# A change to a kernel

A Trainium2 kernel in raw Bass for eight cores. Each change is traced through the code before it is run; then its result is given, and at the end why.

## The inputs

From the reference program:

~~~python
D_MODEL = 1024
BATCH = 1
SEQ = 512
DEPTH = 1
MEM_LEN = 256
EPS = 1e-6
ROPE_THETA = 10000.0
HG_HEADS = 4
HG_DK = 128
HG_DV = 128
HG_WIDTH = HG_HEADS * HG_DK
HG_CHUNK = 64
DSA_HEADS = 8
DSA_Q_LORA = 256
DSA_KV_LORA = 128
DSA_NOPE = 64
DSA_ROPE = 32
DSA_VDIM = 64
DSA_WIDTH = DSA_HEADS * DSA_VDIM
IDX_HEADS = 8
IDX_DIM = 64
TOPK_MAX = 256
Q_BLOCK = 128
MEM_HEADS = 4
MEM_DH = 128
MEM_WIDTH = MEM_HEADS * MEM_DH
D_FF = 4 * D_MODEL
N_BRANCH = 3
IN_SPLITS = (HG_WIDTH, HG_WIDTH, HG_WIDTH, HG_WIDTH,
             DSA_Q_LORA, DSA_KV_LORA, DSA_ROPE, IDX_DIM, IDX_HEADS,
             MEM_WIDTH,
             N_BRANCH * D_MODEL)
IN_WIDTH = sum(IN_SPLITS)
kernel_name = 'hybrid_hgrn2_dsa_memxattn_block'
_drawn_inputs = setup_inputs
def setup_inputs(seed: int = 0) -> dict:
    key = jax.random.key(seed)
    ks = jax.random.split(key, 32)
    f32 = jnp.float32
    def nrm(k, shape, fan_in):
        return jax.random.normal(k, shape, f32) * fan_in ** -0.5
    def gain(k, shape):
        return 1.0 + 0.05 * jax.random.normal(k, shape, f32)
    L = DEPTH
    return {
        'x': jax.random.normal(ks[0], (BATCH, SEQ, D_MODEL), f32),
        'mem': jax.random.normal(ks[1], (BATCH, MEM_LEN, D_MODEL), f32),
        'attn_norm_w': gain(ks[2], (L, D_MODEL)),
        'w_in': nrm(ks[3], (L, D_MODEL, IN_WIDTH), D_MODEL),
        'hgrn_lower_bounds': 0.5 * jax.random.normal(ks[4], (L + 1, HG_WIDTH), f32),
        'hgrn_out_norm_w': gain(ks[5], (L, HG_WIDTH)),
        'dsa_q_norm_w': gain(ks[6], (L, DSA_Q_LORA)),
        'dsa_kv_norm_w': gain(ks[7], (L, DSA_KV_LORA)),
        'dsa_kidx_norm_w': gain(ks[8], (L, IDX_DIM)),
        'dsa_w_uq': nrm(ks[9], (L, DSA_Q_LORA, DSA_HEADS, DSA_NOPE), DSA_Q_LORA),
        'dsa_w_qr': nrm(ks[10], (L, DSA_Q_LORA, DSA_HEADS, DSA_ROPE), DSA_Q_LORA),
        'dsa_w_uk': nrm(ks[11], (L, DSA_HEADS, DSA_NOPE, DSA_KV_LORA), DSA_NOPE),
        'dsa_w_uv': nrm(ks[12], (L, DSA_HEADS, DSA_KV_LORA, DSA_VDIM), DSA_KV_LORA),
        'dsa_w_qidx': nrm(ks[13], (L, DSA_Q_LORA, IDX_HEADS, IDX_DIM), DSA_Q_LORA),
        'mem_norm_w': gain(ks[14], (L, D_MODEL)),
        'w_mem_kv': nrm(ks[15], (L, D_MODEL, 2 * MEM_WIDTH), D_MODEL),
        'w_br_hgrn': nrm(ks[16], (L, HG_WIDTH, D_MODEL), HG_WIDTH),
        'w_br_dsa': nrm(ks[17], (L, DSA_WIDTH, D_MODEL), DSA_WIDTH),
        'w_br_mem': nrm(ks[18], (L, MEM_WIDTH, D_MODEL), MEM_WIDTH),
        'w_out': nrm(ks[19], (L, D_MODEL, D_MODEL), D_MODEL),
        'mlp_norm_w': gain(ks[20], (L, D_MODEL)),
        'w_mlp_up': nrm(ks[21], (L, D_MODEL, D_FF), D_MODEL),
        'w_mlp_down': nrm(ks[22], (L, D_FF, D_MODEL), D_FF),
        'final_norm_w': gain(ks[23], (D_MODEL,)),
    }
def setup_inputs(seed=0):
    import zlib
    import numpy as np
    out = dict(_drawn_inputs(seed))
    spreads = {}
    factors = {'hgrn_out_norm_w': 15.557,
     'dsa_q_norm_w': 3.111,
     'dsa_kv_norm_w': 5.195,
     'dsa_kidx_norm_w': 3.577,
     'mem_norm_w': 8.0,
     'mlp_norm_w': 3.957}
    for name, (base, spread) in spreads.items():
        noise = np.random.default_rng([zlib.crc32(name.encode()), seed]).standard_normal(out[name].shape)
        drawn = base * np.exp(spread * noise) if base else spread * noise
        out[name] = __import__('jax').numpy.asarray(drawn.astype(out[name].dtype))
    for name, factor in factors.items():
        out[name] = (out[name] * factor).astype(out[name].dtype)
    return out
~~~

## The kernel

This version passes the check below. Parts that the changes do not touch are left out, as marked.

~~~python
from contextlib import ExitStack
import numpy as np
from concourse import mybir
CORES = 8
P = 128
D = 1024
T = 512
M = 256
Q = T // CORES
KT, TT, MT = D // P, T // P, M // P
EPS = 1e-6
H = 4
HP = H // 2
LEVELS = [32, 16, 8, 4, 2, 1]
NL = len(LEVELS)
DH = 8
JH = DH // 2
NOPE, ROPE, VD, LAT, QL, IDX = 64, 32, 64, 128, 256, 64
# ... lines 19 to 21 left out
SM = QL + DH + LAT + QK
# ... lines 23 to 26 left out
MEM_SCALE = P ** -0.5
NEG = -1.0e30
TAKEN = -3.0e38
GROUPS = 4
N = 512
V_ATTN, V_MEM, V_MLP, V_LB = 0, KT, 2 * KT, 3 * KT
V_Q, V_KV, V_HG = V_LB + 2 * H, V_LB + 2 * H + QL // P, V_LB + 2 * H + QL // P + 1
N_COLS = V_HG + H
N_PROJ = 2 * JH * (QK + NOPE)
UNIT = 2048
PE_ORDER = ([("hf", 0, 0), ("hf", 0, 1), ("sm", 0, 0), ("sm", 0, 1), ("gate", 2, 0), ("gate", 2, 1), ("ms",),
# ... lines 38 to 40 left out
            [("sc", j) for j in range(JH)] +
            [("mrs",), ("hv", 0, 0), ("gate", 0, 3), ("hqg", 0), ("hv", 0, 1), ("hqg", 1)] +
# ... lines 43 to 50 stand in the diff
             ("PT", 3), ("pv", 2), ("ocT",), ("pv", 3), ("br", 2), ("br", 1)] +
            [("out",), ("up", 0), ("hss",)] +
            [s for g in range(1, GROUPS) for s in (("up", g), ("uT", g - 1))] +
            [("down", 0), ("fin",), ("uT", GROUPS - 1)] + [("down", g) for g in range(1, GROUPS)] + [("yss",)])
UNITS_OF = {"sm": 1, "hf": 1, "proj": 2, "km": 1, "vm": 1, "mq": 2, "hqg": 1, "hv": 1, "gate": 1, "br": 2,
            "out": 4, "up": 4, "down": 4}
# ... lines 57 to 64 stand in the diff
BY_HALVES = (("br", 1), ("out",))
# ... lines 66 to 72 stand in the diff
SAME_BANK = {("rs",): ("ms",)}
def banks_of(step):
    name, at = step[0], step[1:]
    if name in SPREAD_OVER_TWO:
        return [(name, t) for t in range(SPREAD_OVER_TWO[name])] if not any(at) else []
    if step in WITHIN:
        return WITHIN[step]
    if step in BY_HALVES:
        return [step + (side,) for side in SIDES]
    if name in ("hf", "km"):
        return [(name, 2 * at[0] + at[1])]
    if name in IN_PARTS:
# ... lines 85 to 92 stand in the diff
    if name in SPREAD_OVER_TWO:
        return max(i for i, step in enumerate(PE_ORDER) if step[0] == name)
    if name in ("pv", "down"):
        return max(i for i, step in enumerate(PE_ORDER) if step[0] == name)
# ... lines 97 to 103 left out
    for at, step in enumerate(PE_ORDER):
        for n, key in enumerate(banks_of(step)):
# ... lines 106 to 112 left out
def last_bank(step):
    name, at = step[0], step[1:]
# ... lines 115 to 121 stand in the diff
        return (name, 2 * at[0] + 1)
    if name in IN_PARTS:
        return step[:-1] if at[-1] == PARTS - 1 else None
    return banks_of(step)[-1]
def unit_table():
    units, first, counted = [], {}, 0
    for step in PE_ORDER:
        if step[0] in IN_SIDES and step[2] == 1:
# ... lines 130 to 134 left out
        first[step] = len(units)
        count = UNITS_OF.get(step[0], 0)
# ... lines 137 to 142 stand in the diff
    return units, first
def last_step(step):
# ... lines 145 to 147 left out
    for n, (step, _, signal) in enumerate(units):
        if step[0] in ("hf", "km"):
            halves += [(n, 0, ("full", banks_of(step)[0])), (n, 1, signal)]
        elif step[0] in SPLIT:
# ... lines 152 to 154 left out
def hybrid_block(nc, x, xown, mem, stream, w_uk, wuv, const, rope_k, rope_q, levmask, mask, cols, rows, final_rows, out):
    f32, r32 = mybir.dt.float32, mybir.dt.float32r
    ALU, ACT, AX = mybir.AluOpType, mybir.ActivationFunctionType, mybir.AxisListType
    TURN = bank_turns()
    UNITS, FIRST = unit_table()
    HALVES = split_table(UNITS)
    top = [-(-nc.sbuf_base // 32) * 32]
    def region(size):
        at = top[0]
        top[0] += -(-size // 32) * 32
        return at
    def place(name, shape, at=None, dt=f32):
        size = int(np.prod(shape[1:])) * 4
        return nc.alloc_sbuf_tensor_at(name, shape, dt, offset=region(size) if at is None else at)
    RING_AT = [region(UNIT * 4) for _ in range(SLOTS)]
    HI_AT = region(UNIT * 4)
# ... lines 171 to 180 stand in the diff
    col = place("col", [P, N_COLS])
    stat = place("stat", [P, 192])
# ... lines 183 to 186 left out
    XS_AT = region(16384)
# ... lines 188 to 192 left out
    uT = place("uT", [P, GROUPS, N], XS_AT)
# ... lines 194 to 199 left out
    V_AT = region(8192)
    v = place("v", [P, TT, H * P], V_AT)
    w_hi += [place(f"w_hi{2 + n}", [P, UNIT // 2], V_AT + n * UNIT * 2, r32) for n in range(2)]
    MH_AT, ML_AT, KV_AT, FREE_AT = XH_AT, XH_AT + 8192, XL_AT, XL_AT + 8192
    mn_hi = place("mn_hi", [P, KT, M], MH_AT, r32)
    mn_lo = place("mn_lo", [P, KT, M], ML_AT, r32)
    lev = place("lev", [P, NL, H * Q], KV_AT)
# ... lines 207 to 220 left out
    mqT = place("mqT", [P, HP * P], TMP2_AT)
    oc = place("oc", [P, HP * P], TMP1_AT)
    ocT = place("ocT", [P, HP * P], TMP2_AT)
    QX_AT = region(6656)
    cq = place("cq", [Q, QL], QX_AT)
    qi = place("qi", [P, JH, IDX], QX_AT + 2560)
# ... lines 227 to 240 stand in the diff
    final_row = place("final_row", [Q + 1, N], RELU_AT + 2048)
    WORK_AT, BIAS_AT = region(2048), region(2048)
    work = place("work", [P, T], WORK_AT)
    res = place("res", [P, N], WORK_AT)
    x_rb = place("x_rb", [P, T], BIAS_AT)
    bias = place("bias", [P, T], BIAS_AT)
    obT = place("obT", [P, JH, Q], BIAS_AT)
    GLA_AT, HG_AT = region(8192), region(5120)
# ... lines 249 to 251 left out
    S = place("S", [P, H * P], GLA_AT)
    qT = place("qT", [P, H * Q], GLA_AT + 2048)
    qd = place("qd", [P, H * Q], GLA_AT + 3072)
# ... lines 255 to 261 stand in the diff
    hg = place("hg", [P, HP * P], HG_AT + 3072)
    oa = place("oa", [P, HP * P], HG_AT + 3072)
    oaT = place("oaT", [P, HP * P], HG_AT + 4096)
    h1 = place("h1", [P, N], HG_AT)
    hT = place("hT", [P, N], HG_AT + 2048)
    GATE_AT = region(6 * N * 4)
    junk_act = place("junk_act", [P, QL], GATE_AT)
    gate = {br: place(f"gate{br}", [P, N], GATE_AT + n * N * 4) for n, br in enumerate((2, 0, 1))}
    levk = place("levk", [P, NL, H * Q], GATE_AT + 6144)
    merged = place("merged", [P, N], GATE_AT + 6144)
    gated = place("gated", [P, N], GATE_AT + 8192)
    mgT = place("mgT", [P, N], GATE_AT + 10240)
    if top[0] > nc.sbuf_top:
        raise ValueError(f"{top[0] - nc.sbuf_top} bytes too many")
    after_vm = (("full", ("vm", MT - 1)), ("vm", 1, 1))
# ... lines 277 to 283 stand in the diff
    early = [(None, GATE_AT + 2 * N * 4, None, ("hv", 1, 1))]
    places = [(None, at, None, None) for at in RING_AT] + extra + early
    slots = [place(f"slot{n}", [P, UNIT], spot[1]) for n, spot in enumerate(places)]
# ... lines 287 to 290 left out
    slot_of, before = [], []
    for n, (step, _, signal) in enumerate(UNITS):
# ... lines 293 to 302 left out
    ident, fold = cst[:, 0:P], cst[:, P:2 * P]
    st = [0]
    def stats(n):
        st[0] += n
        return stat[:, st[0] - n:st[0]]
    one, tick = stats(1), stats(1)
# ... lines 309 to 313 left out
    o_ms, o_rs = stats(HP), stats(HP)
    newton = stats(12)
    lbx = stats(6 * H)
    c0, c1, c2, c3 = stats(H), stats(H), stats(H), stats(H)
    w_raw, w_idx = stats(DH), stats(JH)
    m_max, m_nb, m_sum, m_inv = stats(HP), stats(HP), stats(HP), stats(HP)
# ... lines 320 to 326 stand in the diff
    def half(h, per):
        return slice(Q * (h // per), Q * (h // per) + Q)
    ctx = ExitStack()
    with ctx:
        bank = [ctx.enter_context(nc.psum_tensor(f"bank{n}", [P, N], f32)) for n in range(BANKS)]
        def sem(name):
            return ctx.enter_context(nc.semaphore(name))
        bank_full = [sem(f"bank_full{n}") for n in range(BANKS)]
        bank_taken = [sem(f"bank_taken{n}") for n in range(BANKS)]
        slot_in = [sem(f"slot_in{s}") for s in range(len(slots))]
        unit_used, half_used, first_hi_made, first_lo_made, hi_made, sm_lo_made, split_done = (
            sem("unit_used"), sem("half_used"), sem("first_hi_made"), sem("first_lo_made"), sem("hi_made"),
            sem("sm_lo_made"), sem("split_done"))
# ... lines 340 to 347 stand in the diff
            sem("one_set"), sem("x_lo_made"), sem("x_squared"), sem("x_summed"), sem("x_rstd"))
        m_squared, m_added, m_summed, m_rstd, mn_lo_made = (
            sem("m_squared"), sem("m_added"), sem("m_summed"), sem("m_rstd"), sem("mn_lo_made"))
        lb_diff, lb_exp, lb_ready = sem("lb_diff"), sem("lb_exp"), sem("lb_ready")
        s_squared, s_mean, s_rstd = sem("s_squared"), sem("s_mean"), sem("s_rstd")
        lat_normed, keys_roped, cq_normed = sem("lat_normed"), sem("keys_roped"), sem("cq_normed")
        q_roped, relu_used = sem("q_roped"), sem("relu_used")
        f_ready, log_f_ready, summed, decayed, kd_ready = (
            sem("f_ready"), sem("log_f_ready"), sem("summed"), sem("decayed"), sem("kd_ready"))
        lev_diff, lev_exp, lev_ready, A_ready, qd_ready = (
            sem("lev_diff"), sem("lev_exp"), sem("lev_ready"), sem("A_ready"), sem("qd_ready"))
# ... lines 359 to 368 stand in the diff
        def taken(e, key):
            n, _, _, after = TURN[key]
            e.wait_ge(bank_taken[n], after)
# ... lines 372 to 386 left out
        def first_parts(k0, k1):
            cs = slice(k0 * 2 * P, k1 * 2 * P)
            return slots[slot_of[0]][:, cs], w_hi01[:, cs], w_lo[slot_of[0]][:, cs]
        def bank_of(key):
            return bank[TURN[key][0]]
        def take(instruction, key):
            instruction.then_inc(bank_taken[TURN[key][0]], 1)
        block = ctx.enter_context(nc.Block())
        @block.sync
        def _(sp):
            def load(n):
                s = slot_of[n]
                if before[n]:
# ... lines 400 to 406 stand in the diff
                if kind == "x":
                    sp.dma_start(xr[:, k0:k1, :],
                                 x[:, k0 * T:k1 * T].rearrange("p (k t) -> p k t", t=T)).then_inc(front_in[c], 16)
                else:
                    cs = slice(k0 * 2 * P, k1 * 2 * P)
                    sp.dma_start(slots[slot_of[0]][:, cs], stream[0][:, cs]).then_inc(front_in[c], 16)
            for n in range(1, len(UNITS)):
                step, at, _ = UNITS[n]
                if step == ("sm", 0, 0):
                    sp.dma_start(slots[slot_of[n]][:, 0:2 * SM], stream[n][:, 0:2 * SM]).then_inc(first_half_in, 16)
                if step == ("sm", 1, 0):
                    sp.dma_start(ident, const).then_inc(ident_in, 16)
                if at == 0 and step == ("proj",):
                    sp.dma_start(row[:], rows).then_inc(rows_in, 16)
                    sp.dma_start(rk[:], rope_k.rearrange("p (t c) -> p t c", t=TT)).then_inc(rows_in, 16)
                if step == ("gate", 0, 0):
# ... lines 423 to 440 stand in the diff
        def _(pool):
            count = [0]
            def link(instruction):
                count[0] += 1
                instruction.then_inc(pool_step, 1)
                pool.wait_ge(pool_step, count[0])
            halves_split = [3]
            def split(count):
                for n in range(halves_split[0], halves_split[0] + count):
                    whole, hi, lo = half_parts(n)
                    pool.wait_ge(hi_made, n - 1)
                    pool.tensor_tensor(lo, whole, hi.bitcast(f32), ALU.subtract).then_inc(split_done, 1)
                halves_split[0] += count
# ... lines 454 to 495 left out
        def _(pe):
            def free(key):
                n, _, before_, _ = TURN[key]
                if before_:
                    pe.wait_ge(bank_taken[n], before_)
            def filled(instruction, key):
                instruction.then_inc(bank_full[TURN[key][0]], 1)
            def weights(step, n):
                at = FIRST[step] + n
                pe.wait_ge(slot_in[slot_of[at]], 16 * turn_of[at])
                return slots[slot_of[at]]
# ... lines 507 to 512 left out
            def done_with(instruction, step, n):
                tell(instruction, UNITS[FIRST[step] + n][2])
# ... lines 515 to 526 left out
            def packed(step, key, lhs, width, at=0, ks=2, units=None, first=0, total=None, ready=(), ahead={}):
                units = UNITS_OF[step[0]] if units is None else units
                total = units * ks if total is None else total
                for n in range(units):
                    if n in ahead:
                        ahead[n]()
                    if n in ready:
                        taken(pe, ready[n])
                    w = weights(step, n)
                    for kk in range(ks):
                        kx = first + n * ks + kk
                        for side in range(2):
                            ws = (kk * 2 + side) * width
                            last = pe.matmul(bank_of(key)[side * Q:(side + 1) * Q, at:at + width], lhs(n * ks + kk),
                                             w[:, ws:ws + width], start=kx == 0, stop=kx == total - 1)
                    done_with(last, step, n)
# ... lines 543 to 567 left out
            def of_rows(tile, n):
                c, h = ROWS_OF_HALVES[n] % 4, ROWS_OF_HALVES[n] // 4
                return tile[:, c * P + h * Q:c * P + h * Q + Q]
# ... lines 571 to 593 left out
            for step in PE_ORDER:
# ... lines 595 to 749 left out
                elif name == "kdT":
# ... lines 751 to 764 stand in the diff
                        taken(pe, ("hv", t))
                    free(step)
                    for h in range(H):
                        hs = slice(h * P, (h + 1) * P)
# ... lines 769 to 771 left out
                    filled(last, step)
# ... lines 773 to 787 stand in the diff
                elif name == "br":
# ... lines 789 to 826 left out
                elif name == "up":
                    if at[0] == 0:
                        taken(pe, ("hT", "left"))
# ... lines 830 to 841 stand in the diff
                    free(step)
                    for side in range(2):
# ... lines 844 to 850 left out
                elif name == "down":
# ... lines 852 to 859 stand in the diff
            def link(instruction):
                count[0] += 1
                instruction.then_inc(act_step, 1)
                act.wait_ge(act_step, count[0])
            def copy(dst, key, src=None, scale=1.0):
                full(act, key)
                take(act.activation(dst, bank_of(key)[:] if src is None else src, ACT.Copy, scale=scale), key)
            def split(n):
                at, side, _ = HALVES[n]
                whole, hi, _ = half_parts(n)
                if n == 2:
                    act.wait_ge(first_half_in, 16)
                else:
# ... lines 873 to 878 stand in the diff
            act.wait_ge(lb_diff, 1)
            act.activation(lbx[:, 3 * H:5 * H], lbx[:, H:3 * H], ACT.Exp).then_inc(lb_exp, 1)
            act.wait_ge(first_in, 16)
            for c, (kind, k0, k1) in enumerate(FRONT):
# ... lines 883 to 886 left out
                else:
                    for kk in range(k0, k1):
                        act.activation(x_hi[:, kk, :], xr[:, kk, :], ACT.Copy,
                                       scale=col[:, V_ATTN + kk:V_ATTN + kk + 1]).then_inc(x_hi_made, 1)
# ... lines 891 to 967 left out
            act.activation(eb[:], bo[:], ACT.Exp).then_inc(decayed, 1)
            copy(m_rb[:], ("mrs",), bank_of(("mrs",))[:, 0:M])
# ... lines 970 to 1001 stand in the diff
            split(17)
            copy(mqT[:], ("mqT",), bank_of(("mqT",))[:, 0:HP * P])
# ... lines 1004 to 1041 left out
            for g in range(GROUPS):
                up_relu(g)
# ... lines 1044 to 1051 stand in the diff
            def link(instruction):
                count[0] += 1
                instruction.then_inc(dve_step, 1)
                dve.wait_ge(dve_step, count[0])
# ... lines 1056 to 1095 left out
            take(dve.tensor_scalar(x_ms, bank_of(("ms",))[:, 0:TT], 1.0 / D, EPS, ALU.mult, ALU.add), ("ms",))
# ... lines 1097 to 1169 left out
            dve.tensor_copy(b_last, b[:, :, T - 1]).then_inc(summed, 1)
            for j in range(JH):
                taken(dve, ("sc", j))
                if j == 0:
                    dve.tensor_scalar(work[:], relu[:, 0, :], w_idx[:, 0:1], None, ALU.mult).then_inc(relu_used, 1)
                else:
# ... lines 1176 to 1218 stand in the diff
                take(dve.tensor_tensor(kmT[:, h, :], bank_of(("km", h))[:, 0:M], m_rb[:], ALU.mult), ("km", h))
            dve.wait_ge(o_squared, HP)
            dve.tensor_scalar(o_ms, o_ms, EPS, None, ALU.add).then_inc(o_mean, 1)
# ... lines 1222 to 1231 stand in the diff
                                          bank_of(("oaT",))[:, 0:HP * P].rearrange("p (h t) -> p h t", t=Q), 0.5, weight,
                                          ALU.mult, ALU.mult), ("oaT",))
# ... lines 1234 to 1278 left out
            for n, side in enumerate(SIDES):
                key, cs = ("out", side), slice(n * N // 2, (n + 1) * N // 2)
# ... lines 1281 to 1287 left out
                                       bank_of(key)[:, 0:N // 2].rearrange("p (c t) -> p c t", t=Q), weight, ALU.mult), key)
            full(dve, ("hss",))
# ... lines 1290 to 1305 stand in the diff
    s, t = s[:Q], t[:, :Q]
    levmask = np.concatenate([(s // (2 * m) == t // (2 * m)) & (s % (2 * m) < m) & (t % (2 * m) >= m) for m in LEVELS]
                             + [s == t], axis=1).astype(np.float32)
    own = core * Q + np.arange(Q)
    place = np.concatenate([own, own[0] - (T - Q) + np.arange(T - Q)])
# ... lines 1311 to 1319 left out
        return np.concatenate(out, axis=1).astype(np.float32)
    rope_k = table(np.maximum(place, 0)).reshape(TT, P, QK).transpose(1, 0, 2).reshape(P, TT * QK)
    return const, levmask, mask, rope_k, table(np.concatenate([own, own]))
def weight_units(a):
    w_in, w_kv = a["w_in"][0], a["w_mem_kv"][0]
    hq, hf, hv, hg, sm = (n * H * P for n in range(5))
# ... lines 1326 to 1345 left out
    hqg = np.concatenate([w_in[:, c + s * hh:c + (s + 1) * hh] for s in range(2) for c in (hq, hg)], axis=1)
    br = {0: "w_br_hgrn", 1: "w_br_dsa", 2: "w_br_mem"}
    up, down = a["w_mlp_up"][0], a["w_mlp_down"][0]
    made = {}
    for step in PE_ORDER:
# ... lines 1351 to 1372 left out
            made[step] = by_rows(a[br[n]][0], 2)
        elif name == "out":
# ... lines 1375 to 1380 stand in the diff
    stream = np.zeros((len(units), P, UNIT), np.float32)
# ... lines 1382 to 1398 left out
    for core in range(CORES):
        const, levmask, mask, rope_k, rope_q = shape_constants(core)
        own = tokens[core * Q:(core + 1) * Q]
# ... lines 1402 to 1404 left out
        turned = x.T.reshape(KT, P, T).transpose(1, 0, 2).reshape(P, KT * T)
        packed = np.concatenate([own[:, 0:N], own[:, N:D]], axis=0)
# ... lines 1407 to 1423 left out
~~~

## The check

Each version is built for the chip and then run in the instruction-level simulator with its race detector on. The run must end, and the outputs must be finite and agree with the reference within bounds. A version can fail by a data race, a semaphore race, a deadlock, NaN or inf, wrong values, a read of memory that it has not written, or a refusal by the build. The simulator fills memory that was never written with NaN and refuses most reads of bytes that still belong to an earlier tile.

## Change 1, to the kernel above

~~~diff
--- before.py
+++ after.py
@@ -43,8 +43,7 @@
             [("kdT", t) for t in range(TT)] +
             [("hqg", 2), ("hv", 1, 0), ("hqg", 3), ("hv", 1, 1), ("qT",), ("gate", 1, 0), ("S",), ("gate", 1, 1),
              ("gate", 1, 2), ("mq",), ("gate", 1, 3)] +
-            [("lev", h) for h in range(H)] +
-            [("km", 0, 0), ("km", 0, 1), ("o",), ("km", 1, 0), ("km", 1, 1), ("mqT",), ("qa", 0), ("qa", 1),
+            [("km", 0, 0), ("km", 0, 1), ("lev", 0), ("lev", 1), ("km", 1, 0), ("o",), ("km", 1, 1), ("mqT",), ("qa", 0), ("qa", 1),
              ("vm", 0, 0), ("vm", 0, 1), ("oaT",), ("br", 0), ("vm", 1, 0), ("vm", 1, 1),
              ("mL",), ("lg", 0), ("lg", 1), ("mP",), ("lg", 2), ("lg", 3),
              ("PT", 0), ("mO",), ("PT", 1), ("pv", 0), ("PT", 2), ("pv", 1),
@@ -57,8 +56,8 @@
 WIDTH_OF = {"sm": KT // 2 * SM, "proj": N_PROJ}
 SPLIT = ("sm", "hf", "km", "vm", "hv")
 IN_SIDES = ("sm", "hf", "km", "vm", "hv")
-FRONT = (("w", 0, 4), ("x", 0, 2), ("x", 2, 4), ("w", 4, 8), ("x", 4, 6), ("x", 6, 8))
-HI_OF = (0, 1, 2, 3, 0, 1, 2, 3, 0, 1, 2, 0, 1, 0, 1, 0, 1, 0, 1, 0)
+FRONT = (("w", 0, 2), ("x", 0, 2), ("w", 2, 4), ("x", 2, 4), ("w", 4, 8), ("x", 4, 6), ("x", 6, 8))
+HI_OF = (0, 1, 2, 3, 0, 1, 2, 3, 0, 1, 2, 0, 1, 4, 0, 1, 0, 1, 0, 1)
 SPREAD_OVER_TWO = {"sm": TT, "vm": MT, "hv": TT}
 ROWS_OF_HALVES = (0, 1, 4, 5, 2, 3, 6, 7)
 SIDES = ("left", "right")
@@ -66,7 +65,8 @@
 WITHIN = {("br", 2): [("ob",), ("br", 2)], ("br", 1): [("br", 1, "left"), ("mgT", "left"), ("br", 1, "right")],
           ("out",): [("mgT", "right"), ("out", "left"), ("hT", "left"), ("out", "right")],
           ("up", 0): [("hT", "right"), ("up", 0)]}
-SLOTS = 8
+LAST = ("down", GROUPS - 1)
+SLOTS = 9
 BANKS = 8
 PARTS = 4
 IN_PARTS = ("gate", "hqg")
@@ -85,8 +85,12 @@
         return [step[:-1]] if at[-1] == 0 else []
     if name == "proj":
         return [("qir",), ("qn",)]
-    if name in ("pv", "down"):
+    if name == "o":
+        return [("o", j) for j in range(HP)]
+    if name == "pv":
         return [(name,)] if at[0] == 0 else []
+    if name == "down":
+        return [(name, side) for side in SIDES] if at[0] == 0 else []
     return [step]
 def filled_in(key, n):
     name = key[0]
@@ -115,7 +119,7 @@
     if name == "pv":
         return ("pv",) if at[0] == JH - 1 else None
     if name == "down":
-        return ("down",) if at[0] == GROUPS - 1 else None
+        return ("down", "right") if at[0] == GROUPS - 1 else None
     if name in SPREAD_OVER_TWO:
         return (name, SPREAD_OVER_TWO[name] - 1) if at[0] == 1 else None
     if name in ("hf", "km"):
@@ -137,6 +141,8 @@
         for n in range(count):
             if n == count - 1 and (last_bank(step) or step[0] in IN_SIDES):
                 units.append((step, n, ("full", last_bank(step))))
+            elif step == LAST and n == count // 2 - 1:
+                units.append((step, n, ("full", ("down", "left"))))
             else:
                 counted += 1
                 units.append((step, n, ("used", counted)))
@@ -171,10 +177,9 @@
     w_hi = [place(f"w_hi{n}", [P, UNIT // 2], HI_AT + n * UNIT * 2, r32) for n in range(2)]
     w_hi01 = place("w_hi01", [P, UNIT], HI_AT, r32)
     cst = place("cst", [P, 2 * P])
-    lmask = place("lmask", [Q, (NL + 1) * Q])
-    causal = place("causal", [P, T])
     RK_AT = region(JH * P * 4)
     rk = place("rk", [P, TT, QK], RK_AT)
+    lmask = place("lmask", [P, (NL + 1) * Q], RK_AT)
     qaT = place("qaT", [P, JH, P], RK_AT)
     rq = place("rq", [P, QK])
     row = place("row", [P, IDX])
@@ -227,14 +232,17 @@
     qr = place("qr", [P, JH, ROPE], QX_AT + 4096)
     qn = place("qn", [P, JH * NOPE], QX_AT + 5632)
     uk = place("uk", [P, DH // 2 * LAT], QX_AT)
+    v_odd = place("v_odd", [P, H // 2 * P], QX_AT + 2048)
     u = place("u", [P, 2, N], QX_AT)
     uv = place("uv", [P, DH * VD], QX_AT + 4096)
     XO_AT = region(N * 4)
     xo = place("xo", [P, N], XO_AT)
     xsum = place("xsum", [P, T], XO_AT)
+    causal = place("causal", [P, T], XO_AT)
     RELU_AT = region(4096)
     relu = place("relu", [P, 2, T], RELU_AT)
-    Am = place("Am", [Q, 2, (NL + 1) * Q], RELU_AT)
+    w_hi += [place("w_hi4", [P, UNIT // 2], RELU_AT, r32)]
+    Am = place("Am", [P, H // 2, (NL + 1) * Q], RELU_AT)
     mPT = place("mPT", [P, HP * M], RELU_AT)
     mP = place("mP", [P, HP, M], RELU_AT + 2048)
     olatT = place("olatT", [P, JH * P], RELU_AT)
@@ -255,7 +263,7 @@
     eb = place("eb", [P, H * Q], GLA_AT + 4096)
     bo = place("bo", [P, H * Q], GLA_AT + 5120)
     ko = place("ko", [P, H * Q], GLA_AT + 6144)
-    A = place("A", [Q, H, Q], GLA_AT + 7168)
+    A = place("A", [P, H // 2, Q], GLA_AT + 7168)
     hq = place("hq", [P, HP * P], HG_AT)
     tg = place("tg", [P, HP * P], HG_AT + 1024)
     silu = place("silu", [P, HP * P], HG_AT + 2048)
@@ -277,7 +285,7 @@
     extra = [(("full", ("hv", TT - 1)), FREE_AT, ("hv", 1, 1), None), (("mem", KT), MEM_AT, ("S",), None),
              (("full", ("kdT", TT - 1)), XS_AT, ("kdT", TT - 1), ("lg", 0)),
              (("full", ("S",)), XS_AT + 8192, ("S",), ("PT", 0)),
-             (("full", ("o",)), V_AT, ("o",), None), (("full", ("o",)), GLA_AT, ("o",), None),
+             (("full", ("o", 1)), V_AT, ("o",), None), (("full", ("o", 1)), GLA_AT, ("o",), None),
              (after_vm[0], MH_AT, after_vm[1], None), (after_vm[0], ML_AT, after_vm[1], None),
              (after_vm[0], HI_AT, after_vm[1], None), (("full", ("mO",)), KV_AT, ("mO",), None),
              (("full", ("pv",)), XS_AT + 8192, ("pv", JH - 1), None)]
@@ -320,7 +328,7 @@
     m8 = stats(8)
     d_max, d_sum, d_inv = stats(JH), stats(JH), stats(JH)
     h_ss, h_ms, h_r2 = stats(1), stats(1), stats(1)
-    y_ss, y_ms, y_rs = stats(1), stats(1), stats(1)
+    y_ss, y_ms, y_rs = stats(2), stats(1), stats(1)
     def own(h):
         at = (h % HP) * P + (h // HP) * Q
         return slice(at, at + Q)
@@ -340,8 +348,8 @@
         x_hi_made, xq_made, mn_hi_made, own_scales_made, forget_made = (
             sem("x_hi_made"), sem("xq_made"), sem("mn_hi_made"), sem("own_scales_made"), sem("forget_made"))
         front_in = [sem(f"front_in{c}") for c in range(len(FRONT))]
-        first_half_in, mem_in, ident_in, first_in, rows_in, rq_in, masks_in, uk_in, uv_in, xo_in, final_in = (
-            sem("first_half_in"), sem("mem_in"), sem("ident_in"), sem("first_in"), sem("rows_in"), sem("rq_in"),
+        first_half_in, last_half_in, mem_in, ident_in, first_in, rows_in, rq_in, masks_in, uk_in, uv_in, xo_in, final_in = (
+            sem("first_half_in"), sem("last_half_in"), sem("mem_in"), sem("ident_in"), sem("first_in"), sem("rows_in"), sem("rq_in"),
             sem("masks_in"), sem("uk_in"), sem("uv_in"), sem("xo_in"), sem("final_in"))
         dve_step, act_step, pool_step = sem("dve_step"), sem("act_step"), sem("pool_step")
         one_set, x_lo_made, x_squared, x_summed, x_rstd = (
@@ -359,10 +367,11 @@
         o_squared, o_mean, o_rstd, oa_ready = sem("o_squared"), sem("o_mean"), sem("o_rstd"), sem("oa_ready")
         m_maxed, m_exped = sem("m_maxed"), sem("m_exped")
         d_maxed, d_exped, d_normed = sem("d_maxed"), sem("d_exped"), sem("d_normed")
-        merged_ready, h_squared, fold_made, causal_made = (
-            sem("merged_ready"), sem("h_squared"), sem("fold_made"), sem("causal_made"))
-        y_ready, y_squared, y_mean, y_rstd, res_ready, stored = (
-            sem("y_ready"), sem("y_squared"), sem("y_mean"), sem("y_rstd"), sem("res_ready"), sem("stored"))
+        merged_ready, h_squared, fold_made, causal_made, lmask_in, lmask_made, v_odd_made, bias_made = (
+            sem("merged_ready"), sem("h_squared"), sem("fold_made"), sem("causal_made"), sem("lmask_in"), sem("lmask_made"),
+            sem("v_odd_made"), sem("bias_made"))
+        weighed, y_squared, y_mean, y_rstd, res_ready, stored = (
+            sem("weighed"), sem("y_squared"), sem("y_mean"), sem("y_rstd"), sem("res_ready"), sem("stored"))
         def full(e, key):
             n, fills, _, _ = TURN[key]
             e.wait_ge(bank_full[n], fills)
@@ -400,7 +409,9 @@
                     used(sp, before[n])
                 step, _, _ = UNITS[n]
                 width = WIDTH_OF.get(step[0], UNIT)
-                at = width // 2 if step == ("sm", 0, 0) else 0
+                at = width // 2 if step == ("sm", 0, 0) or n == len(UNITS) - 1 else 0
+                if n == len(UNITS) - 1:
+                    sp.dma_start(slots[s][:, 0:at], stream[n][:, 0:at]).then_inc(last_half_in, 16)
                 sp.dma_start(slots[s][:, at:width], stream[n][:, at:width]).then_inc(slot_in[s], 16)
             sp.dma_start(col[:], cols).then_inc(first_in, 16)
             for c, (kind, k0, k1) in enumerate(FRONT):
@@ -423,18 +434,21 @@
                     sp.dma_start(memr[:], mem.rearrange("p (k m) -> p k m", k=KT)).then_inc(mem_in, 16)
                     sp.dma_start(rq[:], rope_q).then_inc(rq_in, 16)
                 if step == ("hv", 0, 0):
+                    full(sp, ("ms",))
                     sp.dma_start(causal[0:Q, :], mask).then_inc(masks_in, 16)
-                    sp.dma_start(lmask[:], levmask).then_inc(masks_in, 16)
                 if step == ("km", 0, 0):
                     full(sp, ("qnT",))
                     sp.dma_start(uk[:], w_uk).then_inc(uk_in, 16)
                     sp.dma_start(uv[:], wuv).then_inc(uv_in, 16)
+                    sp.dma_start(lmask[0:Q, :], levmask).then_inc(lmask_in, 16)
+                if at == 0 and step == ("out",):
+                    sp.wait_ge(bias_made, 1)
                     sp.dma_start(xo[:], xown).then_inc(xo_in, 16)
                 if at == 0 and step == ("down", 0):
                     full(sp, ("mP",))
                     sp.dma_start(final_row[0:Q + 1:Q, :], final_rows).then_inc(final_in, 16)
                 load(n)
-            sp.wait_ge(res_ready, 1)
+            sp.wait_ge(res_ready, 2)
             sp.dma_start(out, res[:]).then_inc(stored, 16)
             sp.wait_ge(stored, 16)
         @block.gpsimd
@@ -751,14 +765,15 @@
                     pe.wait_ge(kd_ready, H)
                     transposes(step, [b[:, h, at[0] * P:(at[0] + 1) * P] for h in range(H)])
                 elif name == "lev":
-                    h = at[0]
                     pe.wait_ge(lev_ready, 2)
                     free(step)
-                    for n in range(NL):
-                        pe.matmul(bank_of(step)[0:Q, n * Q:(n + 1) * Q], levk[:, n, own(h)], lev[:, n, own(h)],
-                                  start=True, stop=True)
-                    filled(pe.matmul(bank_of(step)[0:Q, NL * Q:(NL + 1) * Q], ko[:, own(h)], qT[:, own(h)],
-                                     start=True, stop=True), step)
+                    for n in range(NL + 1):
+                        for side in range(2):
+                            hs = own(2 * at[0] + side)
+                            l_part, r_part = (levk[:, n, hs], lev[:, n, hs]) if n < NL else (ko[:, hs], qT[:, hs])
+                            last = pe.matmul(bank_of(step)[side * Q:(side + 1) * Q, n * Q:(n + 1) * Q], l_part, r_part,
+                                             start=True, stop=True)
+                    filled(last, step)
                 elif name == "S":
                     for t in range(TT):
                         taken(pe, ("kdT", t))
@@ -773,15 +788,19 @@
                 elif name == "o":
                     taken(pe, ("S",))
                     pe.wait_ge(qd_ready, 1)
-                    pe.wait_ge(A_ready, H)
-                    free(step)
+                    pe.wait_ge(A_ready, H // 2)
+                    pe.wait_ge(v_odd_made, 1)
                     for j in range(HP):
-                        dst = {h: bank_of(step)[half(h, HP), j * P:(j + 1) * P] for h in (j, HP + j)}
-                        for h in dst:
-                            pe.matmul(dst[h], A[:, h, :], v[0:Q, 0, h * P:(h + 1) * P], start=True, stop=False)
-                        for h in dst:
+                        free(("o", j))
+                    dst = [bank_of(("o", h % HP))[half(h, HP), 0:P] for h in range(H)]
+                    for h in range(H):
+                        rs_, ws = slice(h % 2 * Q, (h % 2 + 1) * Q), slice(h * P, (h + 1) * P)
+                        v_part = v_odd[rs_, h // 2 * P:(h // 2 + 1) * P] if h % 2 else v[rs_, 0, ws]
+                        pe.matmul(dst[h], A[rs_, h // 2, :], v_part, start=True, stop=False)
+                    for j in range(HP):
+                        for h in (j, HP + j):
                             last = pe.matmul(dst[h], qd[:, own(h)], S[:, h * P:(h + 1) * P], start=False, stop=True)
-                    filled(last, step)
+                        filled(last, ("o", j))
                 elif name == "oaT":
                     pe.wait_ge(oa_ready, HP)
                     transposes(step, blocks(oa, HP))
@@ -830,12 +849,17 @@
                     free(step)
                     packed(step, step, lambda kk: of_rows(hT, kk), N, ready={2: ("hT", "right")},
                            ahead={} if at[0] else {1: lambda: h1_half(1)})
-                elif name in ("hss", "yss"):
+                elif name == "hss":
                     pe.wait_ge(fold_made, 2)
-                    pe.wait_ge(h_squared if name == "hss" else y_squared, 1)
+                    pe.wait_ge(h_squared, 1)
                     free(step)
-                    filled(pe.matmul(bank_of(step)[:, 0:1], fold, h_ss if name == "hss" else y_ss, start=True, stop=True),
-                           step)
+                    filled(pe.matmul(bank_of(step)[:, 0:1], fold, h_ss, start=True, stop=True), step)
+                elif name == "yss":
+                    free(step)
+                    for right in range(2):
+                        pe.wait_ge(y_squared, right + 1)
+                        last = pe.matmul(bank_of(step)[:, 0:1], fold, y_ss[:, right:right + 1], start=not right, stop=right == 1)
+                    filled(last, step)
                 elif name == "fin":
                     pe.wait_ge(one_set, 1)
                     pe.wait_ge(final_in, 16)
@@ -852,8 +876,33 @@
                     g = at[0]
                     taken(pe, ("uT", g))
                     if g == 0:
-                        free(("down",))
-                    packed(step, ("down",), lambda kk, g=g: of_rows(uT[:, g, :], kk), N, first=g * KT, total=GROUPS * KT)
+                        for side in SIDES:
+                            free(("down", side))
+                    hw = N // 2
+                    for n in range(UNITS_OF["down"]):
+                        if step == LAST:
+                            right, k0 = n // 2, n % 2 * 4
+                            key = ("down", SIDES[right])
+                            for kk in range(4):
+                                if n == UNITS_OF["down"] - 1 and kk < 2:
+                                    pe.wait_ge(last_half_in, 16)
+                                    w = slots[slot_of[FIRST[step] + n]]
+                                else:
+                                    w = weights(step, n)
+                                for side in range(2):
+                                    ws = (kk * 2 + side) * hw
+                                    last = pe.matmul(bank_of(key)[side * Q:(side + 1) * Q, 0:hw], of_rows(uT[:, g, :], k0 + kk),
+                                                     w[:, ws:ws + hw], start=False, stop=k0 + kk == KT - 1)
+                        else:
+                            w = weights(step, n)
+                            for kk in range(2):
+                                for right, key in enumerate(("down", side) for side in SIDES):
+                                    for side in range(2):
+                                        ws = (kk * 2 + side) * N + right * hw
+                                        last = pe.matmul(bank_of(key)[side * Q:(side + 1) * Q, 0:hw],
+                                                         of_rows(uT[:, g, :], 2 * n + kk), w[:, ws:ws + hw],
+                                                         start=g == 0 and n == 0 and kk == 0, stop=False)
+                        done_with(last, step, n)
         @block.scalar
         def _(act):
             count = [0]
@@ -873,6 +922,8 @@
                     act.wait_ge(slot_in[slot_of[at]], 16 * turn_of[at])
                 if hi_before(n) is not None:
                     used(act, HALVES[hi_before(n)][2])
+                elif HI_OF[n] == 4:
+                    act.wait_ge(relu_used, JH)
                 act.activation(hi, whole, ACT.Copy).then_inc(hi_made, 1)
             act.wait_ge(one_set, 1)
             link(act.activation(tick, one, ACT.Exp))
@@ -970,32 +1021,37 @@
             split(10)
             split(11)
             gate_tanh(0)
-            act.wait_ge(masks_in, 32)
+            act.wait_ge(masks_in, 16)
             act.activation(causal[Q:P, :], causal[0:Q, :], ACT.Copy).then_inc(causal_made, 1)
             for t in range(TT):
                 copy(kdT[:, t, :], ("kdT", t))
+            split(12)
             full(act, ("hqg",))
             link(act.activation(tg[:], bank_of(("hqg",))[:, HP * P:2 * HP * P], ACT.Tanh, scale=x_rh))
             link(act.activation(hg[:], bank_of(("hqg",))[:, HP * P:2 * HP * P], ACT.Copy, scale=x_rq))
             take(act.activation(hq[:], bank_of(("hqg",))[:, 0:HP * P], ACT.Copy, scale=x_rq), ("hqg",))
+            split(13)
             for t in range(TT):
                 copy(v[:, t, :], ("hv", t), scale=x_rs[:, t:t + 1])
             copy(qT[:], ("qT",), bank_of(("qT",))[:, 0:H * Q])
-            split(12)
-            copy(S[:], ("S",))
-            act.wait_ge(lev_diff, 1)
-            act.activation(lev[:], lev[:], ACT.Exp).then_inc(lev_exp, 1)
             for kk in range(KT):
                 act.activation(mn_hi[:, kk, :], memr[:, kk, :], ACT.Copy,
                                scale=col[:, V_MEM + kk:V_MEM + kk + 1]).then_inc(mn_hi_made, 1)
-            split(13)
+            copy(S[:], ("S",))
+            taken(act, ("hv", 0))
+            act.activation(v_odd[Q:P, :].rearrange("p (i c) -> p i c", c=P),
+                           v[0:Q, 0, :].rearrange("p (i s c) -> p i s c", s=2, c=P)[:, :, 1, :], ACT.Copy).then_inc(v_odd_made, 1)
+            act.wait_ge(lev_diff, 1)
+            act.activation(lev[:], lev[:], ACT.Exp).then_inc(lev_exp, 1)
+            act.wait_ge(lmask_in, 16)
+            act.activation(lmask[Q:P, :], lmask[0:Q, :], ACT.Copy).then_inc(lmask_made, 1)
             copy(mq[:], ("mq",), bank_of(("mq",))[:, 0:HP * P], scale=x_rq)
             gate_tanh(1)
             split(14)
             split(15)
-            full(act, ("o",))
             for j in range(HP):
-                act.activation(tg[:, 0:P], bank_of(("o",))[:, j * P:(j + 1) * P], ACT.Square, scale=P ** -0.5,
+                full(act, ("o", j))
+                act.activation(tg[:, 0:P], bank_of(("o", j))[:, 0:P], ACT.Square, scale=P ** -0.5,
                                accum_out=o_ms[:, j:j + 1]).then_inc(o_squared, 1)
                 act.wait_ge(o_squared, j + 1)
             split(16)
@@ -1044,8 +1100,14 @@
                 if g:
                     up_square(g - 1)
             up_square(GROUPS - 1)
-            act.wait_ge(y_ready, 1)
-            act.activation(gated[:], h1[:], ACT.Square, scale=D ** -0.5, accum_out=y_ss).then_inc(y_squared, 1)
+            for right, side in enumerate(SIDES):
+                cs = slice(right * N // 2, (right + 1) * N // 2)
+                taken(act, ("down", side))
+                act.activation(gated[:, cs], h1[:, cs], ACT.Square, scale=D ** -0.5,
+                               accum_out=y_ss[:, right:right + 1]).then_inc(y_squared, 1)
+            act.wait_ge(y_rstd, 1)
+            act.wait_ge(weighed, 1)
+            act.activation(res[:, N // 2:N], res[:, N // 2:N], ACT.Copy, scale=y_rs).then_inc(res_ready, 1)
         @block.vector
         def _(dve):
             count = [0]
@@ -1176,43 +1238,43 @@
                     dve.scalar_tensor_tensor(work[:], relu[:, j % 2, :], w_idx[:, j:j + 1], work[:], ALU.mult,
                                              ALU.add).then_inc(relu_used, 1)
                 dve.wait_ge(relu_used, j + 1)
-            link(dve.tensor_copy(relu[0:Q, 0, :], work[Q:P, :]))
-            link(dve.tensor_tensor(work[0:Q, :], work[0:Q, :], relu[0:Q, 0, :], ALU.add))
-            dve.wait_ge(masks_in, 32)
+            link(dve.tensor_copy(bias[0:Q, :], work[Q:P, :]))
+            link(dve.tensor_tensor(work[0:Q, :], work[0:Q, :], bias[0:Q, :], ALU.add))
+            dve.wait_ge(masks_in, 16)
             link(dve.tensor_tensor(work[0:Q, :], work[0:Q, :], causal[0:Q, :], ALU.add))
             link(dve.tensor_copy(work[Q:P, :], work[0:Q, :]))
             for _ in range(ROUNDS):
                 link(dve.max(m8, work[:]))
                 link(dve.match_replace(work[:], m8, work[:], TAKEN))
-            link(dve.tensor_scalar(bias[:], work[:], TAKEN, NEG, ALU.not_equal, ALU.mult))
-            dve.wait_ge(causal_made, 1)
-            link(dve.tensor_tensor(bias[:], bias[:], causal[:], ALU.min))
-            taken(dve, ("hqg",))
-            link(dve.scalar_tensor_tensor(silu[:], tg[:], 1.0, hg[:], ALU.add, ALU.mult))
             full(dve, ("hv", TT - 1))
             for n, m in enumerate(LEVELS):
                 pairs = bo[:].rearrange("p (n m) -> p n m", m=2 * m)
                 ref = pairs[:, :, m - 1:m].to_broadcast([P, H * Q // (2 * m), 2 * m])
                 link(dve.tensor_tensor(lev[:, n, :].rearrange("p (n m) -> p n m", m=2 * m), pairs, ref, ALU.subtract))
             dve.scalar_tensor_tensor(lev[:], lev[:], -1.0, lev[:], ALU.mult, ALU.min).then_inc(lev_diff, 1)
-            taken(dve, ("qT",))
-            dve.wait_ge(decayed, 1)
-            dve.tensor_tensor(qd[:], qT[:], eb[:], ALU.mult).then_inc(qd_ready, 1)
-            dve.wait_ge(lev_exp, 1)
-            spread = lambda tile: tile[:].unsqueeze(1).to_broadcast([P, NL, H * Q])
-            dve.tensor_tensor(levk[:], lev[:], spread(ko), ALU.mult).then_inc(lev_ready, 1)
-            dve.wait_ge(lev_ready, 1)
-            dve.tensor_tensor(lev[:], lev[:], spread(qT), ALU.mult).then_inc(lev_ready, 1)
+            link(dve.tensor_scalar(bias[:], work[:], TAKEN, NEG, ALU.not_equal, ALU.mult))
+            dve.wait_ge(causal_made, 1)
+            dve.tensor_tensor(bias[:], bias[:], causal[:], ALU.min).then_inc(bias_made, 1)
             for kk in range(KT):
                 dve.wait_ge(mn_hi_made, kk + 1)
                 dve.scalar_tensor_tensor(mn_lo[:, kk, :], memr[:, kk, :], col[:, V_MEM + kk:V_MEM + kk + 1],
                                          mn_hi[:, kk, :].bitcast(f32), ALU.mult, ALU.subtract).then_inc(mn_lo_made, 1)
-            for h in range(H):
-                full(dve, ("lev", h))
-                take(dve.tensor_tensor(Am[:, h % 2, :], bank_of(("lev", h))[0:Q, 0:(NL + 1) * Q], lmask[:], ALU.mult),
-                     ("lev", h))
-                taken(dve, ("lev", h))
-                dve.tensor_reduce(A[:, h, :], Am[:, h % 2, :].rearrange("p (n t) -> p t n", t=Q), axis=AX.X,
+            dve.wait_ge(lev_exp, 1)
+            spread = lambda tile: tile[:].unsqueeze(1).to_broadcast([P, NL, H * Q])
+            dve.tensor_tensor(levk[:], lev[:], spread(ko), ALU.mult).then_inc(lev_ready, 1)
+            taken(dve, ("qT",))
+            dve.wait_ge(lev_ready, 1)
+            dve.tensor_tensor(lev[:], lev[:], spread(qT), ALU.mult).then_inc(lev_ready, 1)
+            dve.wait_ge(decayed, 1)
+            dve.tensor_tensor(qd[:], qT[:], eb[:], ALU.mult).then_inc(qd_ready, 1)
+            taken(dve, ("hqg",))
+            link(dve.scalar_tensor_tensor(silu[:], tg[:], 1.0, hg[:], ALU.add, ALU.mult))
+            dve.wait_ge(lmask_made, 1)
+            for p in range(H // 2):
+                full(dve, ("lev", p))
+                take(dve.tensor_tensor(Am[:, p, :], bank_of(("lev", p))[:, 0:(NL + 1) * Q], lmask[:], ALU.mult), ("lev", p))
+                taken(dve, ("lev", p))
+                dve.tensor_reduce(A[:, p, :], Am[:, p, :].rearrange("p (n t) -> p t n", t=Q), axis=AX.X,
                                   op=ALU.add).then_inc(A_ready, 1)
             for h in range(H):
                 full(dve, ("km", h))
@@ -1222,10 +1284,11 @@
             dve.wait_ge(o_rstd, 1)
             for j in range(HP):
                 js = slice(j * P, (j + 1) * P)
-                dve.scalar_tensor_tensor(oa[:, js], bank_of(("o",))[:, js], o_rs[:, j:j + 1], silu[:, js], ALU.mult,
+                dve.scalar_tensor_tensor(oa[:, js], bank_of(("o", j))[:, 0:P], o_rs[:, j:j + 1], silu[:, js], ALU.mult,
                                          ALU.mult).then_inc(oa_ready, 1)
             dve.wait_ge(oa_ready, HP)
-            take(dve.memset(newton[:, 0:1], 0.0), ("o",))
+            for j in range(HP):
+                take(dve.memset(newton[:, 1 + j:2 + j], 0.0), ("o", j))
             weight = col[:, V_HG:V_HG + H].unsqueeze(2).to_broadcast([P, H, Q])
             full(dve, ("oaT",))
             take(dve.scalar_tensor_tensor(oaT[:].rearrange("p (h t) -> p h t", t=Q),
@@ -1290,16 +1353,20 @@
             take(dve.tensor_scalar(h_ms, bank_of(("hss",))[:, 0:1], EPS, None, ALU.add), ("hss",))
             taken(dve, ("hss",))
             link(dve.reciprocal(h_r2, h_ms))
-            full(dve, ("down",))
-            take(dve.scalar_tensor_tensor(h1[:], bank_of(("down",))[:], h_r2, h1[:], ALU.mult, ALU.add), ("down",))
-            taken(dve, ("down",))
-            dve.memset(newton[:, 0:1], 0.0).then_inc(y_ready, 1)
             full(dve, ("fin",))
-            link(dve.tensor_tensor(res[:], h1[:], bank_of(("fin",))[:], ALU.mult))
+            for right, side in enumerate(SIDES):
+                key, cs = ("down", side), slice(right * N // 2, (right + 1) * N // 2)
+                full(dve, key)
+                take(dve.scalar_tensor_tensor(h1[:, cs], bank_of(key)[:, 0:N // 2], h_r2, h1[:, cs], ALU.mult, ALU.add), key)
+                taken(dve, key)
+                last = dve.tensor_tensor(res[:, cs], h1[:, cs], bank_of(("fin",))[:, cs], ALU.mult)
+                if not right:
+                    link(last)
+            last.then_inc(weighed, 1)
             full(dve, ("yss",))
             dve.tensor_scalar(y_ms, bank_of(("yss",))[:, 0:1], EPS, None, ALU.add).then_inc(y_mean, 1)
             dve.wait_ge(y_rstd, 1)
-            dve.tensor_scalar(res[:], res[:], y_rs, None, ALU.mult).then_inc(res_ready, 1)
+            dve.tensor_scalar(res[:, 0:N // 2], res[:, 0:N // 2], y_rs, None, ALU.mult).then_inc(res_ready, 1)
 def shape_constants(core):
     s, t = np.arange(P)[:, None], np.arange(P)[None, :]
     const = (s == t).astype(np.float32)
@@ -1375,6 +1442,10 @@
             made[step] = by_rows_of_halves(a["w_out"][0])
         elif name == "up":
             made[step] = by_rows_of_halves(up[:, n * D:(n + 1) * D])
+        elif step == LAST:
+            turned = down[n * D:(n + 1) * D].reshape(KT, P, D)[list(ROWS_OF_HALVES)].reshape(2, 4, P, 2, 2, N // 2)
+            made[step] = [turned[k0, :, :, :, right].transpose(1, 0, 2, 3).reshape(P, UNIT)
+                          for right in range(2) for k0 in range(2)]
         elif name == "down":
             made[step] = by_rows_of_halves(down[n * D:(n + 1) * D])
     units = [w for step in PE_ORDER if step in made for w in made[step]]
~~~

### Trace

1. The diff by hunk.
   - PE_ORDER: the km steps move ahead of lev, lev shrinks to 2 steps, and km(1,0) stands before o.
   - FRONT has 7 parts. HI_OF gains buffer 4 for half 13. SLOTS goes from 8 to 9.
   - "o" and "down" each become two bank keys. LAST gets a "full" at its second unit.
   - lmask moves to RK_AT and causal to XO_AT. v_odd (QX_AT+2048) and w_hi4 (RELU_AT) are new. Am and A are repacked, and y_ss has 2 columns.
   - New semaphores, beside one more each of `front_in` and `slot_in`: last_half_in, lmask_in, lmask_made, v_odd_made, bias_made, weighed.
   - Sync DMAs move, the PE branches lev/o/yss/down change, ACT and DVE are reordered, the tail is in halves, and the host lays out LAST.

2. Do halves and buffers agree? Two halves per split unit give hf/sm 0..7, hv 8..11, km 12..15, vm 16..19, so 20 entries, and the new HI_OF has 20. Half 12 uses buffer 1, 13 uses 4, 14 uses 0, 15 uses 1. `w_hi` is extended in order (0,1), (2,3), then w_hi4, so index 4 is right. Its size is 1024*4 = 4096 bytes, exactly `RELU_AT = region(4096)`.

3. Who touches RELU_AT around w_hi4? ACT runs `act.wait_ge(relu_used, JH)`, so the four score reads are over. The old later write `tensor_copy(relu[0:Q, 0, :]...)` now goes to `bias`. Am (2*448*4 = 3584 bytes) is written after `full(dve, ("lev", 0))`. PE issues lev 0 after km(0,1), and the Trainium skill's TensorE page says matmuls start and complete in program order. The Pool read of w_hi4 precedes km through split_done. This overlap is ordered.

4. Can ACT hang on split(12) and split(13), now before the v copies? PE cannot pass S without `taken(pe, ("hv", t))`, so the km0 slot must be released earlier. Units before km0, backwards: gate(1,3), mq, mq, gate(1,2), gate(1,1), gate(1,0), hqg3, hv1, hqg2. Nine ring slots, with extras besides, put the predecessor at about hqg2 or earlier, which PE reaches because kdT is copied before split(12). The MEM slot waits on mn_lo and hence on mn_hi, after split(12) here as before. The choosing lines are left out. The unit order up to km0 is unchanged and one slot is added, so printed facts give no cycle.

5. Can km(1,0) before o hang? It needs the Pool's lo of half 14. DVE takes km 0..3 before `o_mean`, in both versions, so Pool must finish 14 and 15 before any o_mean wait. ACT runs split(14) and split(15) before `full(act, ("o", j))`. Half 15 waits for km0 full, which needs neither. Live keys are km0, km1, lev0, lev1, km2, o0, o1, km3: eight banks. DVE drains lev0 and lev1 without needing km, so no cycle shows.

6. lev and A: pair p, side s is head 2p+s. PE writes partitions s*64, columns n*64 up to 448, each start=True and stop=True, so bit clearing harms nothing. DVE multiplies 128 partitions by lmask; rows 64..127 come from ACT after `lmask_in` 16, and `lmask_made` is awaited. A_ready reaches 2 = H//2.

7. o: heads 0 and 2 use rows 0..63 into bank o0, at partitions 0..63 and 64..127. Heads 1 and 3 use rows 64..127 into o1. Could different row tiles meet in one bank? The PSUM page of the Trainium skill warns of that collision; here each bank sees one row tile among the half-height matmuls. The start=True matmuls clear separate quadrants, and the qd matmuls then accumulate. v_odd i=0,1 holds heads 1,3 in rows 64..127, matching h//2.

8. v_odd bytes 2048..3071 of QX: uk ends at 2048, uv starts at 4096. qi (2560..3583) was consumed before the scores, and ACT writes after `copy(S[:], ("S",))`. ACT waits `taken(act, ("hv", 0))` for its own v write. u comes much later.

9. causal over xsum: `full(sp, ("ms",))` precedes the DMA, so PE has read xsum. xo over causal: `sp.wait_ge(bias_made, 1)` follows the last causal read, and DVE had awaited causal_made. lmask over rk: sync's slot waits before km0 reach PE steps after the scores, which use the roped keys. qaT over lmask: qa follows o, which awaited A_ready.

10. mn_hi moves before the S copy. It overwrites XH after `copy(qT[:], ...)`, and qT follows hv(1,1) on PE. gate(1,1..3) could already run beside it in the old order, so their operand is not there. DVE issues lev_diff before waiting for mn_hi, and ACT makes mn_hi before waiting for lev_diff. silu reads tg before A_ready, and ACT's squares over tg come after full o.

11. bias scratch over x_rb: the write is earlier by the top-k rounds. Readers of x_rb lie in left-out lines; nothing printed shows another engine reading it then.

12. down: group 0 starts only at n=0, kk=0, per side and key. LAST units 0,1 are left (k0 = 0,4), units 2,3 right. The host array [P,4,2,256] gives column (kk*2+side)*256, as PE reads; kk<2 covers columns 0..1023, guarded by last_half_in, and kk>=2 awaits slot_in. "full" left comes at unit 1, right at unit 3.

13. Tail: ACT squares each h1 half after taken. yss waits y_squared 1 then 2, with start then stop, and `fold_made` was awaited at hss. The ACT rescale waits y_rstd and weighed. DVE rescales the left half, whose product was linked. res_ready totals 2, as sync waits. The memsets of newton 1 and 2 follow o_rstd.

14. Space: growth is 8192 - 1792 - 2048 = 4352 bytes; the total cannot be formed. FRONT's consumers on PE and DVE are left out, though ACT and sync iterate over it generically.

15. The riskiest new access is w_hi4 in RELU_AT, closed by `act.wait_ge(relu_used, JH)` and by lev following km(0,1). Remaining doubts are the unseen slot choice, the space total and the FRONT consumers. No printed line leads to a failure, so a pass is forecast.

Verdict before the run: it passes the check (chance of passing: 75 in 100).

### Result

The version passed the check.

## Why change 1 passed

A near version failed with a data race:

~~~text
PsumBankConflict: PSUM bank conflict (core 0): PE WRITE(bank1) and the earlier PE WRITE(bank1) both use PSUM bank 1, partitions 0-31, and nothing orders them: the earlier instruction is PE instruction #546 and engine PE is only synchronized with PE instructions through #521. PSUM collision: two Tensor Engine matmuls from different row tiles (stationary operands at SBUF partitions 0 and 64, tiling mode 64x64) write the same PSUM bank quadrant (partitions 0-63 and 0-63) without ordering. The PE array runs different row tiles of one tiling mode concurrently; on trn2 this is NRT error 1004 (PSUM_COLLISION) at 4 or more fp32 columns per matmul and silently wrong sums at 1-2 columns.
[cut]
~~~

From that version to this one (the hunks that bear on the fault; 3 others are left out):

~~~diff
--- before.py
+++ after.py
@@ -86,4 +86,6 @@
     if name == "proj":
         return [("qir",), ("qn",)]
+    if name == "o":
+        return [("o", j) for j in range(HP)]
     if name == "pv":
         return [(name,)] if at[0] == 0 else []
@@ -789,6 +791,7 @@
                     pe.wait_ge(A_ready, H // 2)
                     pe.wait_ge(v_odd_made, 1)
-                    free(step)
-                    dst = [bank_of(step)[half(h, HP), h % HP * P:(h % HP + 1) * P] for h in range(H)]
+                    for j in range(HP):
+                        free(("o", j))
+                    dst = [bank_of(("o", h % HP))[half(h, HP), 0:P] for h in range(H)]
                     for h in range(H):
                         rs_, ws = slice(h % 2 * Q, (h % 2 + 1) * Q), slice(h * P, (h + 1) * P)
@@ -798,5 +801,5 @@
                         for h in (j, HP + j):
                             last = pe.matmul(dst[h], qd[:, own(h)], S[:, h * P:(h + 1) * P], start=False, stop=True)
-                    filled(last, step)
+                        filled(last, ("o", j))
                 elif name == "oaT":
                     pe.wait_ge(oa_ready, HP)
~~~

The riskiest place is the first loop of step `o`. With `A` packed in pairs, `rs_ = slice(h % 2 * Q, (h % 2 + 1) * Q)` puts the stationary operands of heads 0 and 2 at SBUF partitions 0-63 and those of heads 1 and 3 at 64-127. `half(h, HP)` sends heads 0 and 1 to output partitions 0-63.

The near version kept one bank and separated those two heads only by columns, `h % HP * P`. Its message names stationary partitions 0 and 64, mode 64x64, and outputs 0-63 and 0-63. It names no step, but in step `o` the heads with those operands and output partitions are 0 and 1.

The deciding rule is in the message and in the Trainium skill's PSUM page: different row tiles of one tiling mode may not write one bank quadrant unordered, whatever the columns. `bank_of(("o", h % HP))` closes it. HP is 2, so bank and row tile follow the same parity.

The split also keeps accumulation right. By the same page, in one bank head 1's `start=True` would clear head 0's written bits before head 0's `qd` matmul (not run). The kernel before the change was safe because every head used `v[0:Q, 0, ...]`, one row tile, and each `j` finished before the next began.

On a chip. No chip run of this version is shown, and a pass in the simulator leaves that open.

The trace in hindsight. The forecast was right. Step 7 decided it: it paired heads 0 and 2 in o0 and heads 1 and 3 in o1, and found one half-height row tile per bank with starts in separate quadrants. Recounted, no step that the forecast rests on is false. Step 1 is loose where it says that the km steps move ahead of lev: only km(0,0) and km(0,1) do, while km(1,0) and km(1,1) still follow it. The 3584 bytes of `Am`, the 4352 bytes of growth and the 1024-column half of `LAST` all hold.

Steps 4, 9, 10, 11 and 14 rested partly on left-out lines: slot choice, readers of `rk`, gate operands, readers of `x_rb`, and the space total. Step 9 also passed over the printed `full(sp, ("qnT",))` before the `lmask` load. The pass settles space, and slot order and the new FRONT split for the simulator only.

To carry over. When half-height matmuls are repacked so that their stationary operands start at different SBUF partitions, list row tile, bank and output quadrant per matmul. Two row tiles of one tiling mode must not share a bank quadrant unordered, and an interleaved `start=True` must not clear another open group there.
